# A change to a kernel

A Trainium2 kernel in raw Bass. Each change is traced through the code before it is run; then its result is given, and at the end why.

## The inputs

From the reference program:

~~~python
D_MODEL = 1024
BATCH = 1
SEQ = 256
DEPTH = 2
N_HEADS = 8
HEAD_DIM = 128
N_KV_HEADS = 2
Q_PER_KV = N_HEADS // N_KV_HEADS
ATTN_WIDTH = N_HEADS * HEAD_DIM
KV_WIDTH = N_KV_HEADS * HEAD_DIM
IDX_HEADS = 8
IDX_DIM = 64
TOPK_MAX = 256
Q_BLOCK = 128
ROPE_THETA = 500000.0
ROPE_FRACTION = 4
SSD_EXPAND = 2
SSD_INNER = SSD_EXPAND * D_MODEL
SSD_HEAD_DIM = 64
SSD_HEADS = SSD_INNER // SSD_HEAD_DIM
SSD_GROUPS = 4
SSD_HEADS_PER_GROUP = SSD_HEADS // SSD_GROUPS
SSD_STATE = 128
SSD_CONV = 4
SSD_CHUNK = 128
SSD_CONV_DIM = SSD_INNER + 2 * SSD_GROUPS * SSD_STATE
FFN_DIM = 2816
FFN_CONV = 3
NORM_EPS = 1e-6
IN_SPLITS = (ATTN_WIDTH, KV_WIDTH, KV_WIDTH, IDX_HEADS * IDX_DIM, IDX_DIM, IDX_HEADS,
             SSD_INNER, SSD_CONV_DIM, SSD_HEADS, D_MODEL, D_MODEL)
IN_COLS = (ATTN_WIDTH + 2 * KV_WIDTH + IDX_HEADS * IDX_DIM + IDX_DIM + IDX_HEADS
           + SSD_INNER + SSD_CONV_DIM + SSD_HEADS + 2 * D_MODEL)
GRID_W = 64
CTX_LEN = 256
HEAD_DIM_2 = 64
def setup_inputs(seed=0):
    out = dict(first_inputs(seed))
    for name, value in second_inputs(seed + 1).items():
        if name != "x":
            out[name + "_2"] = value
    return out
def setup_inputs(seed=0):
    import zlib
    import numpy as np
    out = dict(_drawn_inputs(seed))
    spreads = {}
    factors = {'ffn_conv_b': 2.752,
     'norm_mix_2': 2.781,
     'mla_q_norm_2': 5.552,
     'mla_kv_norm_2': 2.765,
     'gqa_q_norm_2': 8.0,
     'gqa_k_norm_2': 7.544,
     'na_rpb_2': 8.0,
     'moe_b_rg_2': 5.751,
     'moe_b_re_2': 5.723}
    for name, (base, spread) in spreads.items():
        noise = np.random.default_rng([zlib.crc32(name.encode()), seed]).standard_normal(out[name].shape)
        drawn = base * np.exp(spread * noise) if base else spread * noise
        out[name] = __import__('jax').numpy.asarray(drawn.astype(out[name].dtype))
    for name, factor in factors.items():
        out[name] = (out[name] * factor).astype(out[name].dtype)
    return out
~~~

## The kernel

This version passes the check below. Parts that the changes do not touch are left out, as marked.

~~~python
import itertools
from contextlib import ExitStack
import numpy as np
import concourse.bass as bass
from concourse import mybir
F32 = mybir.dt.float32
U32 = mybir.dt.uint32
ALU = mybir.AluOpType
ACT = mybir.ActivationFunctionType
AX = mybir.AxisListType
P = 128
D = 1024
KD = D // P
SEQ = 256
TT = SEQ // P
# ... lines 16 to 21 left out
INNER, SHD, SHEADS, GROUPS, STATE = 2048, 64, 32, 4, 128
# ... lines 23 to 41 left out
CAP = 64
PAIR = 2 * CAP
ALWAYS = (1, 0)
PC = {}
# ... lines 46 to 50 left out
PCW = _o
# ... lines 52 to 65 left out
def shape_constants():
# ... lines 67 to 95 left out
    rows = SEQ // GRID_W
# ... lines 97 to 104 left out
    where, cols, at = {}, [], 0
# ... lines 106 to 108 left out
        cols.append(np.ascontiguousarray(a, dtype=np.float32).reshape(P, w))
# ... lines 110 to 114 left out
        self.sem = ctx.enter_context(nc.semaphore(name))
        self.name = name
        self.count = 0
    def mark(self, ins, by=1):
        self.count += by
        return (self, self.count)
# ... lines 121 to 123 left out
        self.free = []
class Turn:
    def __init__(self, bufs):
        self.bufs = bufs
        self.n = 0
    def next(self):
        b = self.bufs[self.n % len(self.bufs)]
        self.n += 1
        return b
# ... lines 133 to 155 left out
    for _ in aside:
        pass
RING = 5
class Core:
    def __init__(self, nc, ctx, A, name="", like=None, slots=None):
        self.nc, self.ctx, self.A = nc, ctx, A
# ... lines 162 to 167 left out
        self.held, self.kept = None, []
        self.rest = []
        if like is None:
# ... lines 171 to 173 left out
            self.banks = Turn([Buf(ctx.enter_context(nc.psum_tensor(f"bank{i}", [P, 512], F32))) for i in range(8)])
# ... lines 175 to 178 left out
        else:
            self.waited, self.names, self.slots = dict(like.waited), like.names, slots
            self.banks, self.const, self.eps, self.early = like.banks, like.const, like.eps, None
        self.landed = [Signal(ctx, nc, f"{name}weights_landed{i}") for i in range(len(self.slots))]
        self.ident = self.c("ident")
    def sb(self, name, shape, dt=F32, ctx=None):
        self.names[0] += 1
        return (ctx or self.ctx).enter_context(self.nc.sbuf_tensor(f"{name}_{self.names[0]}", shape, dt))
# ... lines 187 to 193 stand in the diff
    def apart(self, ctx, name, ring, more):
        slots = [self.sb(f"{name}_wslot{i}", [P, 4096], ctx=ctx) for i in range(ring)] + more
        part = Core(self.nc, self.ctx, self.A, f"{name}_", self, slots)
        part.xid, part.xid_ready = self.xid, self.xid_ready
        return part
    def c(self, name):
        at, shape = CONST_AT[name]
        w = int(np.prod(shape))
        ap = self.const[:, at:at + w]
        return ap if len(shape) == 1 else ap.rearrange("p (a b) -> p a b", a=shape[0])
    def due(self, eng, *marks):
        left = []
        for m in marks:
# ... lines 207 to 214 left out
    def move(self, eng, out, in_, *deps):
        sig = self.moved.next()
        for due in self.due(eng, (sig, sig.count) if sig.count else None, *deps):
            eng.wait_ge(*due)
        return sig.mark(eng.dma_start(out, in_).then_inc(sig.sem, 16), 16)
    def flush(self, most=None):
        for _ in range(len(self.rest) if most is None else min(most, len(self.rest))):
            self.rest.pop(0)()
        while most is None and self.rest:
            self.rest.pop(0)()
    def settle(self):
        self.flush()
        marks = [(s, s.count) for s in [self.pe, self.dve, self.act, self.pool] + self.moved.bufs if s.count]
        self.settled = marks
        @self.block.tensor
        def _(e):
            for due in self.due(e, *marks):
                e.wait_ge(*due)
        @self.block.vector
        def _(e):
            for due in self.due(e, *marks):
                e.wait_ge(*due)
        @self.block.scalar
        def _(e):
            for due in self.due(e, *marks):
                e.wait_ge(*due)
        @self.block.gpsimd
        def _(e):
            for due in self.due(e, *marks):
                e.wait_ge(*due)
    def noted(self):
        self.settled = [(s, s.count) for s in (self.pe, self.dve, self.act) if s.count]
# ... lines 247 to 293 left out
        def _(v):
            self.mv = self.dve.mark(v.memset(zero, 0.0).then_inc(self.dve.sem, 1))
# ... lines 296 to 308 left out
        _, kc, n, _, _, _, _ = parts[0]
# ... lines 310 to 318 left out
        self.held = next((j for j, (k, _) in enumerate(self.plan) if k == key), None)
    def let_go(self, *deps):
        self.held = None
        for j, mark in self.kept:
# ... lines 323 to 377 left out
    def tokens_out(self, tiles, xT, n_tiles, deps, use, of=None):
        banks = [self.banks.next() for _ in range(n_tiles)]
# ... lines 380 to 426 left out
        mark = None
# ... lines 428 to 445 left out
        def _(act):
            for due in self.due(act, (self.act, self.act.count)):
                act.wait_ge(*due)
            self.act.mark(act.activation(root, zero, ACT.Sqrt).then_inc(self.act.sem, 1))
# ... lines 450 to 463 left out
    def inverse_rms(self, ctx_bufs, src, width, *deps):
        s, root = self.root_mean(ctx_bufs, src, width, *deps)
        @self.block.vector
        def _(v):
            for due in self.due(v, root):
                v.wait_ge(*due)
            self.m2 = self.dve.mark(v.reciprocal(s.t[:, 2:3], s.t[:, 1:2]).then_inc(self.dve.sem, 1))
# ... lines 471 to 474 left out
        def _(v):
            for due in self.due(v, m, *deps):
                v.wait_ge(*due)
            self.m3 = self.dve.mark(v.tensor_scalar(dst, src, inv, None, ALU.mult).then_inc(self.dve.sem, 1))
        s.free = [self.m3]
# ... lines 480 to 492 left out
        b.free = [use(b.t, m)]
# ... lines 494 to 497 left out
            def _(act):
                for due in self.due(act, *deps):
                    act.wait_ge(*due)
                self.mc = self.act.mark(act.activation(dst, src, ACT.Copy).then_inc(self.act.sem, 1))
        else:
            @self.block.vector
            def _(v):
                for due in self.due(v, *deps):
                    v.wait_ge(*due)
                self.mc = self.dve.mark(v.tensor_copy(dst, src).then_inc(self.dve.sem, 1))
# ... lines 508 to 529 left out
        a.free = b.free = [self.mr]
        return self.mr
    def attend(self, w, q, k, values, nk, bias, first, put, deps, biased=()):
# ... lines 533 to 536 left out
        def _(pe):
            for due in self.due(pe, *deps, *b.free):
                pe.wait_ge(*due)
            self.ma = self.pe.mark(pe.matmul(b.t[:, 0:nk], q, k, start=True, stop=True).then_inc(self.pe.sem, 1))
        ready = self.ma
        b.free = None
        yield
        s, st = w["prob"].next(), w["stat"].next()
        st.free, stfree = [], st.free
# ... lines 546 to 557 left out
        def _(act):
            for due in self.due(act, top, *s.free):
                act.wait_ge(*due)
            self.ma = self.act.mark(act.activation(s.t[:, 0:nk], b.t[:, 0:nk], ACT.Exp, bias=st.t[:, 0:1],
                                                   accum_out=st.t[:, 1:2]).then_inc(self.act.sem, 1))
        b.free = [self.ma]
# ... lines 564 to 575 left out
        b2.free = None
# ... lines 577 to 579 left out
        b2.free = [m]
        @self.block.vector
        def _(v):
            for due in self.due(v, exps):
                v.wait_ge(*due)
            self.ma = self.dve.mark(v.reciprocal(st.t[:, 2:3], st.t[:, 1:2]).then_inc(self.dve.sem, 1))
# ... lines 586 to 596 left out
        pt.free = [self.ma]
# ... lines 598 to 600 left out
        def _(v):
            for due in self.due(v, summed, inverse, *row.free):
                v.wait_ge(*due)
            self.ma = self.dve.mark(v.tensor_scalar(dst, b3.t[:, 0:dv], st.t[:, 2:3], None, ALU.mult)
                                    .then_inc(self.dve.sem, 1))
        scaled = self.ma
        st.free = b3.free = [scaled]
        yield
        put.finished(scaled)
    def attend_pair(self, w, q, k, values, nk, bias, first, dst, done, deps, biased=()):
# ... lines 611 to 623 left out
        st.free, stfree = [], st.free
# ... lines 625 to 662 left out
        def _(v):
            for due in self.due(v, exps[1]):
                v.wait_ge(*due)
            self.ma = self.dve.mark(v.reciprocal(st.t[:, 4:6], st.t[:, 2:4]).then_inc(self.dve.sem, 1))
# ... lines 667 to 681 left out
        st.free, summed = [self.ma], self.ma
# ... lines 683 to 687 left out
        def _(v):
            for due in self.due(v, summed, sm):
                v.wait_ge(*due)
            self.ma = self.dve.mark(v.tensor_tensor(dst, b3.t[:, 0:P], spread.t[:, :], ALU.mult).then_inc(self.dve.sem, 1))
        b3.free = spread.free = [self.ma]
        done.append(self.ma)
        yield
    def share_banks(self, w):
        bufs = self.banks.bufs
# ... lines 697 to 699 left out
        self.K, self.bufs, self.oT, self.first, self.t = K, bufs, oT, first, t
        self.per, self.width, self.done = per, width, done
        self.taken, self.marks, self.sets = 0, [], []
# ... lines 703 to 709 left out
        K = self.K
# ... lines 711 to 718 left out
        row.free = [turned]
        self.done.append(copied)
def work_buffers(K, ctx, width=D, rows=2):
# ... lines 722 to 729 left out
def plan_first(K, l):
    A = K.A
    win = A["w_in"][l]
    def ada(j):
        K.plan_tile(("ada", l, j), A["w_ada_2"][l], 0, KD, 512 * j, 512)
# ... lines 735 to 741 left out
    K.plan_tile(("dt", l), win, 0, KD, COL["dt"], SHEADS)
    for n in range(2):
        K.plan_tile(("pa", l, n), A["w_proj_attn"][l], 0, KD, 512 * n, 512)
    for n in (4, 5, 0, 1, 2, 3):
        K.plan_tile(("xbc", l, n), win, 0, KD, COL["xbc"] + 512 * n, 512)
        if n < 4:
            ada(n)
    for name, i in SSD_ORDER:
        if name == "ada":
            ada(i)
# ... lines 752 to 758 left out
    for j in (8, 9, 10):
        ada(j)
    for j in range(6):
# ... lines 762 to 764 left out
        if j == 0:
            ada(11)
    for n in range(2):
        for k, kc in enumerate((8, 8, 6)):
            K.plan_tile(("fd", l, n, k), A["ffn_w_down"][l], 1024 * k, kc, 512 * n, 512)
def rows_to_hT(K, w, x, tiles, hT, scale_cols, shift_cols, deps):
    out = []
    for t in tiles:
        xn = w["xn"].next()
        m = K.norm_rows(w, x(t), xn.t[:, :], D, *deps, *xn.free)
        out += turn_into_hT(K, xn, t, hT, scale_cols, shift_cols, m, deps)
    return out
def turn_into_hT(K, xn, t, hT, scale_cols, shift_cols, m, deps):
    out = []
    for h in range(2):
# ... lines 780 to 791 left out
                                                          ALU.mult, ALU.add).then_inc(K.dve.sem, 1))
            return K.mh
        mp, md = K.transposed([xn.t[:, (4 * h + j) * P:(4 * h + j + 1) * P] for j in range(4)], use, m)
# ... lines 795 to 801 stand in the diff
        w["ropea"], w["ropeb"] = (K.turn(ctx, n, 2, [P, 256]) for n in ("ropea", "ropeb"))
        w["prob"] = K.turn(ctx, "prob", 5, [P, SEQ])
# ... lines 804 to 864 left out
        hdeps = [*hready(0), *hready(1)]
# ... lines 866 to 897 left out
                def _(act):
                    for due in K.due(act, K.mx, *r.free):
                        act.wait_ge(*due)
                    K.my = K.act.mark(act.activation(r.t[:, :], b.t[:, 0:SEQ], ACT.Relu).then_inc(K.act.sem, 1))
# ... lines 902 to 930 left out
        K.tokens_later(("q", l, 1), xT, TT, hdeps, selecting(qs[1], 2))
        K.tokens_later(("kv", l), xT, TT, hdeps, selecting(use_kv, 1))
        gm = {}
        def use_gate(n):
            return lambda t, bank, mk: K.copy(1, gate[:, t, 512 * n:512 * n + 512], bank, mk)
        held = K.banks.bufs.pop()
        def gates():
            for n in range(2):
                yield from K.tokens_pieces(("ga", l, n), xT, TT, hdeps, use_gate(n), held, 2)
            i, wd, landed = K.take(("dt", l))
            for t in range(TT):
                @block.tensor
                def _(pe):
                    for due in K.due(pe, landed, *held.free):
                        pe.wait_ge(*due)
                    for k in range(KD):
                        ins = pe.matmul(held.t[:, 64 * t:64 * t + SHEADS], xT(k, t), wd[:, k, :], start=(k == 0), stop=(k == KD - 1))
                    K.mt = K.pe.mark(ins.then_inc(K.pe.sem, 1))
                steps.append((held.t[:, 64 * t:64 * t + SHEADS], K.mt))
# ... lines 950 to 952 left out
        steps = []
# ... lines 954 to 977 left out
        for t in range(TT):
            @block.scalar
            def _(act):
# ... lines 981 to 986 stand in the diff
                def _(v):
                    for due in K.due(v, mk, gm[t]):
                        v.wait_ge(*due)
                    K.mg = K.dve.mark(v.tensor_tensor(acc[:, t, 512 * n:512 * n + 512], bank,
                                                      gate[:, t, 512 * n:512 * n + 512], ALU.mult).then_inc(K.dve.sem, 1))
# ... lines 992 to 1098 stand in the diff
        padded = K.turn(scope, "padded", 3, [P, SEQ + CONV - 1])
        conv = K.turn(scope, "conv", 3, [P, SEQ])
        for n in (4, 5, 0, 1, 2, 3):
            def use(j, bank, mk):
# ... lines 1103 to 1105 left out
                def _(v):
                    for due in K.due(v, *pd.free):
                        v.wait_ge(*due)
                    K.ms = K.dve.mark(v.memset(pd.t[:, 0:CONV - 1], 0.0).then_inc(K.dve.sem, 1))
                m = K.copy(1, pd.t[:, CONV - 1:CONV - 1 + SEQ], bank, mk, *pd.free)
                @block.vector
                def _(v):
                    for due in K.due(v, m, K.ms, *cv.free):
                        v.wait_ge(*due)
                    for i in range(CONV):
                        tap = cols("conv_w", ch * CONV + i)
                        if i == 0:
                            ins = v.tensor_scalar(cv.t[:, :], pd.t[:, 0:SEQ], tap, cols("conv_b", ch),
# ... lines 1119 to 1127 left out
                def _(act):
                    for due in K.due(act, K.mv):
                        act.wait_ge(*due)
                    K.ml = K.act.mark(act.activation(xbcT[:, ch, :], cv.t[:, :], ACT.Silu).then_inc(K.act.sem, 1))
# ... lines 1132 to 1134 left out
            K.features_out(("xbc", l, n), lambda k: hT[:, k, 0:SEQ], SEQ, hdeps, use)
            if n < 4:
                ada.step(n)
# ... lines 1138 to 1141 left out
        for each in sets.bufs:
            each.free = [(K.act, K.act.count), (K.dve, K.dve.count)]
        normed = []
        def group(g):
# ... lines 1146 to 1154 left out
                def _(act):
                    for due in K.due(act, mk, *prev):
                        act.wait_ge(*due)
                    K.mz = K.act.mark(act.activation(zs[:, t, :], bank, ACT.Silu).then_inc(K.act.sem, 1))
# ... lines 1159 to 1169 left out
            for t in range(TT):
                def use(bank, mk):
                    @block.vector
                    def _(v):
# ... lines 1174 to 1178 left out
                        K.mv = K.dve.mark(v.tensor_tensor(hv(xdt[:, t, :]), hv(bank[:, :]), per_head(t, DTV), ALU.mult).then_inc(K.dve.sem, 1))
                    xm[t] = [K.mv]
                    if t == 0:
                        @block.vector
                        def _(v):
                            K.mv = K.dve.mark(v.tensor_tensor(hv(xdec[:, :]), hv(bank[:, :]), per_head(t, W2), ALU.mult).then_inc(K.dve.sem, 1))
# ... lines 1185 to 1190 left out
            def _(pe):
                for due in K.due(pe, bm[0], xm["dec"], *b.free):
                    pe.wait_ge(*due)
                K.mp = K.pe.mark(pe.matmul(b.t[:, :], brow[:, :], xdec[:, :], start=True, stop=True).then_inc(K.pe.sem, 1))
# ... lines 1195 to 1198 left out
            def chunk(t):
# ... lines 1200 to 1202 left out
                def _(pe):
                    for due in K.due(pe, convd[16 + g], convd[20 + g], *b.free):
                        pe.wait_ge(*due)
                    K.mp = K.pe.mark(pe.matmul(b.t[:, 0:P], BT[:, tl], CT[:, tl], start=True, stop=True).then_inc(K.pe.sem, 1))
# ... lines 1207 to 1211 left out
                for q, hs in enumerate(heads):
# ... lines 1213 to 1231 left out
                    def _(act):
                        for due in K.due(act, K.mv):
                            act.wait_ge(*due)
                        for i, h in enumerate(hs):
                            K.ml = K.act.mark(act.activation(dc.t[:, 4 * q + i, :], dc.t[:, 4 * q + i, :], ACT.Exp,
                                                             bias=dts[:, t, NCS, h:h + 1]).then_inc(K.act.sem, 1))
# ... lines 1238 to 1264 left out
                    def _(pe):
                        for due in K.due(pe, sm, *bo.free):
                            pe.wait_ge(*due)
                        K.mo = K.pe.mark(pe.matmul(bo.t[:, :], CT[:, tl], state[:, :], start=True, stop=True).then_inc(K.pe.sem, 1))
                @block.vector
                def _(v):
# ... lines 1271 to 1274 left out
                    if t == 1:
                        for due in K.due(v, m, K.mo):
                            v.wait_ge(*due)
                        m = K.dve.mark(v.tensor_tensor(hv(tm), hv(bo.t[:, :]), per_head(t, ECS), ALU.mult).then_inc(K.dve.sem, 1))
# ... lines 1279 to 1289 left out
                def use(bank, mk):
                    for j in range(4):
                        @block.vector
                        def _(v):
                            for due in K.due(v, mk):
                                v.wait_ge(*due)
                            K.mv = K.dve.mark(v.tensor_scalar(bT[:, 4 * g + j, tl], bank[:, j * P:(j + 1) * P],
                                                              cols("ssd_norm", 4 * g + j), None, ALU.mult).then_inc(K.dve.sem, 1))
                    return K.mv
                mp, md = K.transposed([y[:, j * P:(j + 1) * P] for j in range(4)], use, m)
# ... lines 1300 to 1336 left out
        merged = {}
# ... lines 1338 to 1356 left out
        (i, w, landed), bank = taken[n], K.banks.next()
# ... lines 1358 to 1366 left out
        part, mark = x[:, t, 512 * n:512 * n + 512], K.mp
        @K.block.vector
        def _(v):
            for due in K.due(v, mark):
                v.wait_ge(*due)
            K.mg = K.dve.mark(v.tensor_tensor(part, part, bank.t[:, :], ALU.add).then_inc(K.dve.sem, 1))
        bank.free = [K.mg]
# ... lines 1374 to 1382 left out
class Modulation:
    def __init__(self, K, ctx, modrows):
        self.K, self.modrows = K, modrows
        self.bias = K.sb("adabias", [P, 8, P], ctx=ctx)
        self.rows = K.turn(ctx, "adarow", 2, [P, P])
        self.read = []
    def biases(self, l, first, n):
        K, self.l, self.loaded = self.K, l, []
        @K.block.gpsimd
        def _(g):
            src = K.A["b_ada_2"][l, 512 * first:512 * (first + n)].rearrange("(j q c) -> q j c", q=P // COLS, c=P)
            for q in range(P // COLS):
                self.loaded.append(K.move(g, self.bias[COLS * q:COLS * (q + 1), 0:n, :],
                                          src[q].partition_broadcast(COLS), *self.read))
    def step(self, j):
        K, n = self.K, P // COLS
# ... lines 1399 to 1412 left out
        def _(v):
            for due in K.due(v, K.mp, *self.loaded, *r.free):
                v.wait_ge(*due)
            K.mv = K.dve.mark(v.tensor_tensor(r.t[:, :], b.t[:, 0:P], self.bias[:, j % 8, :], ALU.add)
                              .then_inc(K.dve.sem, 1))
        b.free = self.read = [K.mv]
        summed = K.mv
        @K.block.gpsimd
        def _(g):
            r.free = []
            for s in range(2):
                dst = self.modrows[self.l, j // 2, s, 512 * (j % 2):512 * (j % 2) + 512].rearrange("(q c) -> q c", c=P)
                r.free.append(K.move(g, dst, r.t[s:P:COLS, :], summed))
    def steps(self, j):
        self.step(j)
        yield
def first_ffn(K, l, x, hT, cols, merged, ada, following, second=None):
    block = K.block
    with ExitStack() as ctx:
# ... lines 1432 to 1436 left out
        normed, hdeps = {}, []
# ... lines 1438 to 1457 left out
            def _(v):
                for due in K.due(v, *pd.free):
                    v.wait_ge(*due)
                K.ms = K.dve.mark(v.memset(pd.t[:, 0:FCONV - 1], 0.0).then_inc(K.dve.sem, 1))
# ... lines 1462 to 1482 left out
                def _(act):
                    for due in K.due(act, c):
                        act.wait_ge(*due)
                    gm[j] = K.act.mark(act.activation(gates[:, j, :], gates[:, j, :], ACT.Silu).then_inc(K.act.sem, 1))
# ... lines 1487 to 1491 left out
                def _(v):
                    for due in K.due(v, c, gm[j]):
                        v.wait_ge(*due)
                    K.mv = K.dve.mark(v.tensor_tensor(actT[:, 4 * n + j, :], gates[:, j, :], d.t[:, :], ALU.mult).then_inc(K.dve.sem, 1))
# ... lines 1496 to 1507 left out
                def _(v):
                    for due in K.due(v, mk):
                        v.wait_ge(*due)
                    K.mg = K.dve.mark(v.tensor_tensor(part, part, bank, ALU.add).then_inc(K.dve.sem, 1))
# ... lines 1512 to 1520 left out
class Following:
    def __init__(self, K, x_of, hT, diag, stat, first, scale_cols, shift_cols, deps, final=None):
        self.K, self.x_of, self.hT, self.diag, self.stat, self.first, self.final = K, x_of, hT, diag, stat, first, final
# ... lines 1524 to 1526 left out
        K, self.junk = self.K, w["junk"]
# ... lines 1528 to 1530 left out
            def _(g):
                self.row = row, K.move(g, row, self.final.partition_broadcast(P), *ada.read)
# ... lines 1533 to 1535 left out
        K, x = self.K, self.x_of(t)
# ... lines 1537 to 1548 left out
        def _(v):
            for due in K.due(v, m):
                v.wait_ge(*due)
            K.mx = K.dve.mark(v.tensor_scalar(self.diag[:, t, :], K.ident, inv, None, ALU.mult).then_inc(K.dve.sem, 1))
        self.made[t] = K.mx
    def ready(self, t):
        if t in self.turned:
            return self.turned[t]
        K, u, out = self.K, t - self.first, []
        deps = self.deps()
        for h in range(2):
            b = K.banks.next()
# ... lines 1561 to 1585 left out
def first_block(K, x, xdeps, modrows):
    A, block = K.A, K.block
    K.fill(K.pm[:2])
    second = K.second = Second(K, K.ctx, x, modrows)
    with ExitStack() as ctx:
        hT = K.sb("h1T", [P, KD, SEQ], ctx=ctx)
# ... lines 1592 to 1597 stand in the diff
            def _(act):
                for due in K.due(act, K.fetched):
                    act.wait_ge(*due)
                K.ml = K.act.mark(act.activation(silu[:, :], K.early[:, 0:2 * KD], ACT.Silu).then_inc(K.act.sem, 1))
# ... lines 1602 to 1610 left out
        ada = Modulation(K, ctx, modrows)
        diag, stat = second.diag, second.stat
        for l in range(2):
            cols = lambda n, i: colt[:, l * PCW + PC[n] + i:l * PCW + PC[n] + i + 1]
            rows = lambda n: rowt[:, PR[n] + 32 * l:PR[n] + 32 * (l + 1)]
            flat = second.hT[:, :, :].rearrange("p k n -> p (k n)")
            acc = flat[:, 0:TT * D].rearrange("p (t d) -> p t d", t=TT)
            if l == 0:
                start = Following(K, lambda t: x[:, t, :], hT, diag, stat, 0, lambda k, t: K.early[:, 2 * KD + k:2 * KD + k + 1], None,
                                  lambda: [K.fetched])
                start.junk = Turn([Buf(acc[:, 0, :])])
                for t in range(TT):
                    start.arrived(t, None)
                hready = start.ready
                hready(0)
                second.load(colt)
                ada.silu_c = conditioning()
                after = lambda k, t: colt[:, PCW + PC["norm_mix"] + k:PCW + PC["norm_mix"] + k + 1]
                following = Following(K, lambda t: x[:, t, :], hT, diag, stat, 0, after, None, lambda: [])
# ... lines 1630 to 1637 stand in the diff
            first_ffn(K, l, x, hT, cols, merged, ada, following, second if l else None)
        @block.vector
        def _(v):
            for b in ada.rows.bufs:
                for due in K.due(v, *b.free):
                    v.wait_ge(*due)
        @block.scalar
        def _(act):
            for b in ada.rows.bufs:
                for due in K.due(act, *b.free):
                    act.wait_ge(*due)
# ... lines 1649 to 1679 left out
def modulation_columns(K, l, rows, both, cols, fetched, loaded):
    shift, gain = both[:, 0], both[:, 1]
    def use(bank, mk):
        @K.block.vector
        def _(v):
            for due in K.due(v, mk, *loaded):
# ... lines 1686 to 1690 left out
            for s in range(2):
                K.mg = K.dve.mark(v.scalar_tensor_tensor(out=gain[:, s, :], in0=gain[:, s, :], scalar=1.0,
                                                         in1=cols("norm_mix", 8 * l, 8), op0=ALU.add, op1=ALU.mult)
# ... lines 1694 to 1701 left out
        b.free = list(K.settled)
# ... lines 1703 to 1730 left out
def joint_attention(K, hT, hready, oT, cols, rowt, fetch_gate):
    block = K.block
    with ExitStack() as ctx:
# ... lines 1734 to 1740 left out
        flat = oT[:, :, :].rearrange("p k n -> p (k n)")
# ... lines 1742 to 1753 left out
        def use_low(width, norm, dst):
            def use(t, bank, mk):
# ... lines 1756 to 1768 left out
                def put(bk, mk2):
                    for j in range(width // P):
                        @block.vector
                        def _(v):
                            for due in K.due(v, mk2):
                                v.wait_ge(*due)
                            K.mv = K.dve.mark(v.tensor_scalar(dst[:, j, t * P:(t + 1) * P], bk[:, j * P:(j + 1) * P],
                                                              cols(norm, j, 1), None, ALU.mult).then_inc(K.dve.sem, 1))
# ... lines 1777 to 1781 left out
        def head_norm(rows, heads, norm, t, *marks):
# ... lines 1783 to 1801 left out
            def _(v):
                for due in K.due(v, K.ml):
                    v.wait_ge(*due)
                m = K.dve.mark(v.reciprocal(sm[:, 0:heads], sm[:, 8:8 + heads]).then_inc(K.dve.sem, 1))
# ... lines 1806 to 1929 left out
    K.y_dram = []
# ... lines 1931 to 1934 left out
        def _(g):
            K.move(g, K.y_dram[l][first * CAP:, :].rearrange("(b p) d -> p b d", p=CAP),
                   K.const[0:CAP, 0:D].unsqueeze(1).broadcast_to([CAP, nb - first, D]))
# ... lines 1938 to 1940 left out
    K.windows = K.nc.dram_tensor("bias_windows", [GRID_W, HC, SPAN_R, GRID_W], F32).ap()
    @K.block.gpsimd
    def _(g):
        K.spread = []
# ... lines 1945 to 1948 left out
def neighbourhood_attention(K, hT, hready, oT, spare, late, fetch_gate):
    block = K.block
    rows_n = SEQ // GRID_W
    with ExitStack() as ctx:
# ... lines 1953 to 1960 left out
        def fetch(n):
            b, marks = bias.next(), []
# ... lines 1963 to 1971 left out
        def add_window(n):
            b, marks = fetched[n]
# ... lines 1974 to 2005 left out
        hdeps = hready(2, 0)
# ... lines 2007 to 2055 left out
def run_experts(K, bufs, l, blocks, slots, h_rows, y_dram, begun=None):
# ... lines 2057 to 2060 left out
    rows_of = lambda pair: slice(CAP * (pair[0] % 2), CAP * (pair[-1] % 2) + CAP)
# ... lines 2062 to 2085 left out
        (s, mk), pr = got[i], rows_of(pairs[i])
# ... lines 2087 to 2104 left out
        s.free = [K.mp]
        turned[i] = (xt, ready)
    def widen(i):
        xt, ready = turned[i]
        a_ = hid.next()
        marks = []
# ... lines 2111 to 2127 left out
            def _(act):
                for due in K.due(act, K.mp, *g_.free):
                    act.wait_ge(*due)
                K.ml = K.act.mark(act.activation(g_.t[mine, :], bk.t[other, :], ACT.Silu).then_inc(K.act.sem, 1))
# ... lines 2132 to 2141 left out
        xt.free = [K.mp]
        hidden[i] = (a_, marks)
    def turn_hidden(i):
        (a_, marks), pr = hidden[i], rows_of(pairs[i])
# ... lines 2146 to 2153 left out
        a_.free = [K.mp]
        m = K.copy(0, at.t[:, :, pr], bk.t[:, :].rearrange("p (k t) -> p k t", k=4)[:, :, pr], K.mp, *at.free)
        bk.free = [m]
# ... lines 2157 to 2176 left out
            def _(g):
                y.free = [K.move(g, y_dram[b * CAP:(b + 1) * CAP, 512 * h:512 * h + 512], y.t[CAP * h:CAP * h + CAP, :], mm)
                          for h in range(2)]
            stored.extend(y.free)
        at.free = [K.mp]
# ... lines 2182 to 2202 left out
    def _(pe):
        for due in K.due(pe, ready):
            pe.wait_ge(*due)
    @K.block.scalar
    def _(act):
        for due in K.due(act, ready):
            act.wait_ge(*due)
    @K.block.gpsimd
    def _(g):
        for due in K.due(g, ready):
            g.wait_ge(*due)
    @K.block.sync
    def _(sp):
        for due in K.due(sp, ready):
            sp.wait_ge(*due)
# ... lines 2218 to 2230 left out
    for b, marks in kept:
        b.free = marks
class Experts:
    def __init__(self, K, l, streams, hT, modrows, rowt, octx, like=None):
        self.K, self.l, self.streams, self.hT, self.modrows, self.rowt, self.octx = K, l, streams, hT, modrows, rowt, octx
        self.tiles, self.nb = blocks_of(l)
        self.nx = self.nb - EXPERTS
        flat = hT[:, :, :].rearrange("p k n -> p (k n)")
# ... lines 2239 to 2250 left out
        self.marks = {}
# ... lines 2252 to 2258 left out
        K, l = self.K, self.l
# ... lines 2260 to 2279 left out
        self.raw.bufs[1].free = [K.mv]
        self.rows_ready = [K.mv, *got]
    def route(self, ctx, out):
        K, l, T = self.K, self.l, self.tiles
# ... lines 2284 to 2333 left out
        for _ in out:
# ... lines 2335 to 2416 left out
        flat = oh[:, :, :, :].rearrange("p t k e -> p (t k) e")
# ... lines 2418 to 2454 left out
    def weigh(self, ctx):
        K, T, nx = self.K, self.tiles, self.nx
# ... lines 2457 to 2474 left out
        K.xid_ready, K.xid = K.mx, self.xid
        @K.block.scalar
        def _(act):
            for due in K.due(act, K.md):
                act.wait_ge(*due)
            K.act.mark(act.activation(ex[:, :, :], late[:, :, :], ACT.Exp).then_inc(K.act.sem, 1))
            K.ml = K.act.mark(act.activation(dif[:, :], dif[:, :], ACT.Exp).then_inc(K.act.sem, 1))
# ... lines 2482 to 2494 left out
    def run(self, rows, gate):
        K, l = self.K, self.l
        self.yg, self.gate, self.gm = Turn([Buf(rows[:, D * i:D * (i + 1)]) for i in range(4)]), gate, []
        @K.block.gpsimd
        def _(g):
            for _, s in self.streams:
                self.gm.append(K.move(g, gate[:, s, :], self.modrows[l, MG2, s].partition_broadcast(P), *K.settled))
        with ExitStack() as ctx:
            bufs = expert_buffers(K, ctx, self.tiles)
# ... lines 2504 to 2510 left out
        for _ in range(2):
# ... lines 2512 to 2515 left out
        K, t = self.K, self.behind.pop(0)
# ... lines 2517 to 2528 left out
        K, wts = self.K, self.wts
        y0, m0 = self.ys[t][0]
        @K.block.scalar
        def _(act):
            for due in K.due(act, m0, K.mw):
                act.wait_ge(*due)
            self.scaled[t] = K.act.mark(act.activation(y0.t, y0.t, ACT.Copy, scale=wts[:, t, 0:1]).then_inc(K.act.sem, 1))
    def blend(self, t):
        K, wts = self.K, self.wts
        (y0, _), (y1, m1) = self.ys[t]
# ... lines 2539 to 2544 left out
        y1.free = [self.blended[t]]
    def finish(self, t):
        K, xt = self.K, self.x_of(t)
        (y0, _), (y1, _) = self.ys[t]
        @K.block.vector
        def _(v):
            for due in K.due(v, self.blended[t], *self.gm):
                v.wait_ge(*due)
            for due in K.due(v, K.dve.mark(v.tensor_tensor(y0.t, y0.t, self.gate[:, self.s_of(t), :], ALU.mult).then_inc(K.dve.sem, 1))):
                v.wait_ge(*due)
            K.mv = K.dve.mark(v.tensor_tensor(xt, xt, y0.t, ALU.add).then_inc(K.dve.sem, 1))
        y0.free = [K.mv]
        return K.mv, y1
def last_norm(K, x, M, row_src, ctx, out):
    row, stat = K.sb("row", [P, D], ctx=ctx), K.turn(ctx, "stat", 2, [P, 4])
    @K.block.gpsimd
    def _(g):
        K.ms = K.move(g, row[:, :], row_src.partition_broadcast(P), *K.settled)
# ... lines 2563 to 2569 left out
        mark, junk = M.finish(t)
        normed[t] = K.root_mean((Turn([junk]), stat), x[:, t, :], D, mark)
    for t in range(TT):
        xt, (st, m) = x[:, t, :], normed[t]
        @K.block.vector
        def _(v):
            for due in K.due(v, m, rm):
                v.wait_ge(*due)
            for due in K.due(v, K.dve.mark(v.reciprocal(st.t[:, 2:3], st.t[:, 1:2]).then_inc(K.dve.sem, 1))):
# ... lines 2579 to 2582 left out
        def _(g):
            stored.append(K.move(g, out[t * P:(t + 1) * P, :], xt, K.mv))
    @K.block.gpsimd
    def _(g):
        for due in K.due(g, *stored):
            g.wait_ge(*due)
    yield
class Second:
    def __init__(self, K, ctx, x, modrows):
        self.K, self.x, self.modrows = K, x, modrows
        self.hT = K.sb("hT", [P, KD, NT2 * P], ctx=ctx)
        self.colt = K.sb("cols2", [P, PDW], ctx=ctx)
        self.rowt = K.sb("rows2", [P, PRW], ctx=ctx)
        self.xc = K.sb("xc", [P, TT, D], ctx=ctx)
# ... lines 2597 to 2599 left out
        flat = self.hT[:, :, :].rearrange("p k n -> p (k n)")
        self.rows = [flat[0:4 * KD, TT * D + P * l:TT * D + P * (l + 1)] for l in range(2)]
        self.hdeps = {}
    def load(self, colt):
        K = self.K
        @K.block.gpsimd
        def _(g):
            K.move(g, colt[:, :], K.A["cols1"])
            self.loaded = [K.move(g, self.colt[:, :], K.A["cols2"]),
                           K.move(g, self.rowt[:, :], K.A["rows"].partition_broadcast(P))]
    def cols(self, n, i, c):
        return self.colt[:, PD[n] + i:PD[n] + i + c]
    def beside(self, w):
        K = self.K
# ... lines 2614 to 2635 left out
        self.rest = Following(self.K, lambda t: self.x[:, t, :], self.hT, diag, stat, 2, lambda k, t: gain()[:, 0, k:k + 1],
                              lambda k, t: shift()[:, 0, k:k + 1], lambda: self.mods[0][2], self.K.A["norm_final_w"])
# ... lines 2638 to 2640 left out
def second_block(K, x, modrows, out):
    A, block, nc = K.A, K.block, K.nc
    S = K.second
    hT, rowt, xc, cols = S.hT, S.rowt, S.xc, S.cols
    x_of = lambda t: xc[:, t, :] if t < 2 else x[:, t - 2, :]
    s_of = lambda t: 1 if t < 2 else 0
    flat = hT[:, :, :].rearrange("p k n -> p (k n)")
# ... lines 2648 to 2655 left out
                def _(g):
                    for s, row in enumerate(g1):
                        gm.append(K.move(g, row, modrows[0, MG1, s].partition_broadcast(P), read))
# ... lines 2659 to 2669 left out
        (_, m0), (_, m1) = M.ys[3]
        K.let_go(m0, m1)
        shift, gain, mdeps = S.mods[1]
        rows = Following(K, x_of, hT, diag, stat, 0, lambda k, t: gain[:, s_of(t), k:k + 1],
                         lambda k, t: shift[:, s_of(t), k:k + 1], lambda: mdeps)
# ... lines 2675 to 2707 left out
                def _(g):
                    gm.append(K.move(g, g1, modrows[1, MG1, 0].partition_broadcast(P), read))
# ... lines 2710 to 2731 left out
    rows = [f(i[n]).reshape(-1) for n in ("ssd_dt_bias", "ssd_a_log", "ssd_d", "gqa_q_norm_2", "gqa_k_norm_2")]
# ... lines 2733 to 2745 left out
def build_program(nc, A, out):
    with ExitStack() as ctx:
        K = Core(nc, ctx, A)
        x = K.sb("x", [P, TT, D])
        modrows = nc.dram_tensor("mod_rows", [2, 6, 2, D], F32).ap()
# ... lines 2751 to 2756 left out
        def _(g):
            K.pm = [K.move(g, K.const[:, :], A["constants"]),
                    K.move(g, x[:, :, :], A["x"].rearrange("(t p) d -> p t d", p=P))]
        @K.block.vector
        def _(v):
            K.pm.append(K.dve.mark(v.memset(K.eps[:, :], EPS).then_inc(K.dve.sem, 1)))
# ... lines 2763 to 2785 left out
~~~

## The check

Each version is built for the chip and then run in the instruction-level simulator with its race detector on. The run must end, and the outputs must be finite and agree with the reference within bounds. A version can fail by a data race, a semaphore race, a deadlock, NaN or inf, wrong values, a read of memory that it has not written, or a refusal by the build. The simulator fills memory that was never written with NaN and refuses most reads of bytes that still belong to an earlier tile.

## Change 1, to the kernel above

~~~diff
--- before.py
+++ after.py
@@ -187,7 +187,7 @@
     def turn(self, ctx, name, n, shape, dt=F32):
         return Turn([Buf(self.sb(f"{name}{i}", shape, dt, ctx)) for i in range(n)])
     def begin(self):
-        self.stretch = self.nc.Block()
+        self.stretch = self.nc.Block(no_gpsimd_drain=True)
         self.block = self.stretch.__enter__()
     def end(self):
         self.stretch.__exit__(None, None, None)
@@ -795,7 +795,7 @@
         xn.free = [mp]
         out.append(md)
     return out
-def first_attention(K, l, hT, hready, acc, gate):
+def first_attention(K, l, hT, hready, acc, gate, dts, rows_of):
     block = K.block
     with ExitStack() as ctx:
         w = work_buffers(K, ctx, 0, 0)
@@ -981,6 +981,8 @@
                 for due in K.due(act, (K.act, K.act.count)):
                     act.wait_ge(*due)
                 gm[t] = K.act.mark(act.activation(gate[:, t, :], gate[:, t, :], ACT.Sigmoid).then_inc(K.act.sem, 1))
+        small, held.free = step_sizes(K, dts, rows_of, steps)
+        K.banks.bufs.append(held)
         for n in range(2):
             def use(t, bank, mk):
                 @block.vector
@@ -992,107 +994,107 @@
                 return K.mg
             K.tokens_out([("pa", l, n)], lambda k, t: oT[:, k, t * P:(t + 1) * P], TT, attended, use)
         K.settle()
-    return held, steps
-def first_ssd(K, l, hT, hdeps, acc, cols, rows, ada, gate, spare, held, steps):
+    return small
+DTV, ADT, CS, NCS, ECS, W1, W2, W3 = range(8)
+def step_sizes(K, dts, rows, steps):
+    small = []
+    def use_dt(t, bank, mk):
+        d = lambda i: dts[:, t, i, :]
+        @K.block.vector
+        def _(v):
+            for due in K.due(v, mk):
+                v.wait_ge(*due)
+            m = K.dve.mark(v.tensor_tensor(d(W1), bank[:, 0:SHEADS], rows("dt_bias"), ALU.add).then_inc(K.dve.sem, 1))
+            for due in K.due(v, m):
+                v.wait_ge(*due)
+            m = K.dve.mark(v.tensor_scalar(d(W2), d(W1), -1.0, None, ALU.mult).then_inc(K.dve.sem, 1))
+            for due in K.due(v, m):
+                v.wait_ge(*due)
+            K.md = K.dve.mark(v.tensor_tensor(d(W2), d(W2), d(W1), ALU.min).then_inc(K.dve.sem, 1))
+        @K.block.scalar
+        def _(act):
+            for due in K.due(act, K.md):
+                act.wait_ge(*due)
+            m = K.act.mark(act.activation(d(W3), d(W2), ACT.Exp).then_inc(K.act.sem, 1))
+            K.me = K.act.mark(act.activation(d(NCS), rows("a_log"), ACT.Exp).then_inc(K.act.sem, 1))
+            for due in K.due(act, m):
+                act.wait_ge(*due)
+        @K.block.vector
+        def _(v):
+            for due in K.due(v, K.me):
+                v.wait_ge(*due)
+            for due in K.due(v, K.dve.mark(v.tensor_scalar(d(CS), d(W3), 1.0, None, ALU.add).then_inc(K.dve.sem, 1))):
+                v.wait_ge(*due)
+            K.mf = K.dve.mark(v.tensor_scalar(d(ECS), d(CS), -1.0, None, ALU.add).then_inc(K.dve.sem, 1))
+            for due in K.due(v, K.mf):
+                v.wait_ge(*due)
+            for due in K.due(v, K.dve.mark(v.tensor_tensor(d(ECS), d(ECS), d(W3), ALU.subtract).then_inc(K.dve.sem, 1))):
+                v.wait_ge(*due)
+            for due in K.due(v, K.dve.mark(v.reciprocal(d(W2), d(CS)).then_inc(K.dve.sem, 1))):
+                v.wait_ge(*due)
+            for due in K.due(v, K.dve.mark(v.tensor_tensor(d(ECS), d(ECS), d(W2), ALU.mult).then_inc(K.dve.sem, 1))):
+                v.wait_ge(*due)
+        @K.block.scalar
+        def _(act):
+            for due in K.due(act, K.mf, (K.dve, K.dve.count)):
+                act.wait_ge(*due)
+            K.me = K.act.mark(act.activation(d(W3), d(CS), ACT.Ln).then_inc(K.act.sem, 1))
+        @K.block.vector
+        def _(v):
+            for due in K.due(v, K.me):
+                v.wait_ge(*due)
+            for due in K.due(v, K.dve.mark(v.tensor_tensor(d(W3), d(W3), d(ECS), ALU.subtract).then_inc(K.dve.sem, 1))):
+                v.wait_ge(*due)
+            for due in K.due(v, K.dve.mark(v.tensor_scalar(d(W1), d(W1), 0.0, None, ALU.max).then_inc(K.dve.sem, 1))):
+                v.wait_ge(*due)
+            for due in K.due(v, K.dve.mark(v.tensor_tensor(d(DTV), d(W1), d(W3), ALU.add).then_inc(K.dve.sem, 1))):
+                v.wait_ge(*due)
+            K.md = K.dve.mark(v.scalar_tensor_tensor(out=d(ADT), in0=d(DTV), scalar=-1.0, in1=d(NCS),
+                                                     op0=ALU.mult, op1=ALU.mult).then_inc(K.dve.sem, 1))
+        K.rest.append(lambda m=K.md: sums(t, d, m))
+        return K.md
+    def sums(t, d, mark):
+        b = K.banks.next()
+        @K.block.tensor
+        def _(pe):
+            for due in K.due(pe, mark, *b.free):
+                pe.wait_ge(*due)
+            pe.matmul(b.t[:, 0:SHEADS], K.c("upto"), d(ADT), start=True, stop=True)
+            K.mp = K.pe.mark(pe.matmul(b.t[:, 64:64 + SHEADS], K.c("ones"), d(ADT), start=True, stop=True).then_inc(K.pe.sem, 1))
+        @K.block.vector
+        def _(v):
+            for due in K.due(v, K.mp):
+                v.wait_ge(*due)
+            K.dve.mark(v.tensor_scalar(d(NCS), b.t[:, 0:SHEADS], -1.0, None, ALU.mult).then_inc(K.dve.sem, 1))
+            m = K.dve.mark(v.tensor_copy(d(CS), b.t[:, 0:SHEADS]).then_inc(K.dve.sem, 1))
+            for due in K.due(v, m):
+                v.wait_ge(*due)
+            m = K.dve.mark(v.tensor_tensor(d(W1), b.t[:, 64:64 + SHEADS], d(CS), ALU.subtract).then_inc(K.dve.sem, 1))
+            K.mf = m
+        b.free = [K.mf]
+        @K.block.scalar
+        def _(act):
+            for due in K.due(act, K.mf):
+                act.wait_ge(*due)
+            K.act.mark(act.activation(d(ECS), d(CS), ACT.Exp).then_inc(K.act.sem, 1))
+            K.me = K.act.mark(act.activation(d(W2), d(W1), ACT.Exp).then_inc(K.act.sem, 1))
+        @K.block.vector
+        def _(v):
+            for due in K.due(v, K.me):
+                v.wait_ge(*due)
+            K.md = K.dve.mark(v.tensor_tensor(d(W2), d(W2), d(DTV), ALU.mult).then_inc(K.dve.sem, 1))
+        small.extend([K.md, K.me])
+    marks = [use_dt(t, bank, mk) for t, (bank, mk) in enumerate(steps)]
+    return small, marks
+def first_ssd(K, l, hT, hdeps, acc, cols, rows, ada, gate, spare, dts, small):
     block = K.block
     with ExitStack() as ctx:
         w = work_buffers(K, ctx, 0, 0)
         xbcT = K.sb("xbcT", [P, XCH, SEQ], ctx=ctx)
         bT = xbcT
-        dts = K.sb("dts", [P, TT, 8, SHEADS], ctx=ctx)
         decay = Turn([Buf(spare[:, HPG * P * i:HPG * P * (i + 1)].rearrange("p (e l) -> p e l", e=HPG)) for i in range(2)]
                      + K.turn(ctx, "decay", 2, [P, HPG, P]).bufs)
         xT = lambda k, t: hT[:, k, t * P:(t + 1) * P]
-        DTV, ADT, CS, NCS, ECS, W1, W2, W3 = range(8)
-        small = []
-        def use_dt(t, bank, mk):
-            d = lambda i: dts[:, t, i, :]
-            @block.vector
-            def _(v):
-                for due in K.due(v, mk):
-                    v.wait_ge(*due)
-                m = K.dve.mark(v.tensor_tensor(d(W1), bank[:, 0:SHEADS], rows("dt_bias"), ALU.add).then_inc(K.dve.sem, 1))
-                for due in K.due(v, m):
-                    v.wait_ge(*due)
-                m = K.dve.mark(v.tensor_scalar(d(W2), d(W1), -1.0, None, ALU.mult).then_inc(K.dve.sem, 1))
-                for due in K.due(v, m):
-                    v.wait_ge(*due)
-                K.md = K.dve.mark(v.tensor_tensor(d(W2), d(W2), d(W1), ALU.min).then_inc(K.dve.sem, 1))
-            @block.scalar
-            def _(act):
-                for due in K.due(act, K.md):
-                    act.wait_ge(*due)
-                m = K.act.mark(act.activation(d(W3), d(W2), ACT.Exp).then_inc(K.act.sem, 1))
-                K.me = K.act.mark(act.activation(d(NCS), rows("a_log"), ACT.Exp).then_inc(K.act.sem, 1))
-                for due in K.due(act, m):
-                    act.wait_ge(*due)
-            @block.vector
-            def _(v):
-                for due in K.due(v, K.me):
-                    v.wait_ge(*due)
-                for due in K.due(v, K.dve.mark(v.tensor_scalar(d(CS), d(W3), 1.0, None, ALU.add).then_inc(K.dve.sem, 1))):
-                    v.wait_ge(*due)
-                K.mf = K.dve.mark(v.tensor_scalar(d(ECS), d(CS), -1.0, None, ALU.add).then_inc(K.dve.sem, 1))
-                for due in K.due(v, K.mf):
-                    v.wait_ge(*due)
-                for due in K.due(v, K.dve.mark(v.tensor_tensor(d(ECS), d(ECS), d(W3), ALU.subtract).then_inc(K.dve.sem, 1))):
-                    v.wait_ge(*due)
-                for due in K.due(v, K.dve.mark(v.reciprocal(d(W2), d(CS)).then_inc(K.dve.sem, 1))):
-                    v.wait_ge(*due)
-                for due in K.due(v, K.dve.mark(v.tensor_tensor(d(ECS), d(ECS), d(W2), ALU.mult).then_inc(K.dve.sem, 1))):
-                    v.wait_ge(*due)
-            @block.scalar
-            def _(act):
-                for due in K.due(act, K.mf, (K.dve, K.dve.count)):
-                    act.wait_ge(*due)
-                K.me = K.act.mark(act.activation(d(W3), d(CS), ACT.Ln).then_inc(K.act.sem, 1))
-            @block.vector
-            def _(v):
-                for due in K.due(v, K.me):
-                    v.wait_ge(*due)
-                for due in K.due(v, K.dve.mark(v.tensor_tensor(d(W3), d(W3), d(ECS), ALU.subtract).then_inc(K.dve.sem, 1))):
-                    v.wait_ge(*due)
-                for due in K.due(v, K.dve.mark(v.tensor_scalar(d(W1), d(W1), 0.0, None, ALU.max).then_inc(K.dve.sem, 1))):
-                    v.wait_ge(*due)
-                for due in K.due(v, K.dve.mark(v.tensor_tensor(d(DTV), d(W1), d(W3), ALU.add).then_inc(K.dve.sem, 1))):
-                    v.wait_ge(*due)
-                K.md = K.dve.mark(v.scalar_tensor_tensor(out=d(ADT), in0=d(DTV), scalar=-1.0, in1=d(NCS),
-                                                         op0=ALU.mult, op1=ALU.mult).then_inc(K.dve.sem, 1))
-            K.rest.append(lambda m=K.md: sums(t, d, m))
-            return K.md
-        def sums(t, d, mark):
-            b = K.banks.next()
-            @block.tensor
-            def _(pe):
-                for due in K.due(pe, mark, *b.free):
-                    pe.wait_ge(*due)
-                pe.matmul(b.t[:, 0:SHEADS], K.c("upto"), d(ADT), start=True, stop=True)
-                K.mp = K.pe.mark(pe.matmul(b.t[:, 64:64 + SHEADS], K.c("ones"), d(ADT), start=True, stop=True).then_inc(K.pe.sem, 1))
-            @block.vector
-            def _(v):
-                for due in K.due(v, K.mp):
-                    v.wait_ge(*due)
-                K.dve.mark(v.tensor_scalar(d(NCS), b.t[:, 0:SHEADS], -1.0, None, ALU.mult).then_inc(K.dve.sem, 1))
-                m = K.dve.mark(v.tensor_copy(d(CS), b.t[:, 0:SHEADS]).then_inc(K.dve.sem, 1))
-                for due in K.due(v, m):
-                    v.wait_ge(*due)
-                m = K.dve.mark(v.tensor_tensor(d(W1), b.t[:, 64:64 + SHEADS], d(CS), ALU.subtract).then_inc(K.dve.sem, 1))
-                K.mf = m
-            b.free = [K.mf]
-            @block.scalar
-            def _(act):
-                for due in K.due(act, K.mf):
-                    act.wait_ge(*due)
-                K.act.mark(act.activation(d(ECS), d(CS), ACT.Exp).then_inc(K.act.sem, 1))
-                K.me = K.act.mark(act.activation(d(W2), d(W1), ACT.Exp).then_inc(K.act.sem, 1))
-            @block.vector
-            def _(v):
-                for due in K.due(v, K.me):
-                    v.wait_ge(*due)
-                K.md = K.dve.mark(v.tensor_tensor(d(W2), d(W2), d(DTV), ALU.mult).then_inc(K.dve.sem, 1))
-            small.extend([K.md, K.me])
-        held.free = [use_dt(t, bank, mk) for t, (bank, mk) in enumerate(steps)]
-        K.banks.bufs.append(held)
         convd = {}
         ada.biases(l, 0, 8)
         scope = ExitStack()
@@ -1592,6 +1594,7 @@
         silu = K.sb("silu_c", [P, 2 * KD], ctx=ctx)
         spread = K.sb("silu_spread", [P, KD, COLS], ctx=ctx)
         colt = K.sb("cols1", [P, 2 * PCW], ctx=ctx)
+        dts = K.sb("dts", [P, TT, 8, SHEADS], ctx=ctx)
         rowt = second.rowt
         def conditioning():
             @block.scalar
@@ -1630,8 +1633,8 @@
             else:
                 hready = following.ready
                 following = second.latent_rows(diag, stat)
-            held, steps = first_attention(K, l, hT, hready, acc, second.xc)
-            merged = first_ssd(K, l, hT, [*hready(0), *hready(1)], acc, cols, rows, ada, second.xc, flat[:, TT * D:], held, steps)
+            small = first_attention(K, l, hT, hready, acc, second.xc, dts, rows)
+            merged = first_ssd(K, l, hT, [*hready(0), *hready(1)], acc, cols, rows, ada, second.xc, flat[:, TT * D:], dts, small)
             if l == 0:
                 spread_bias(K)
                 expert_rows(K)
~~~

### Trace

1. Hunks in order.
 - `begin`: `nc.Block()` becomes `nc.Block(no_gpsimd_drain=True)`. No buffer is touched.
 - `first_attention` gains the parameters `dts` and `rows_of`.
 - After the Sigmoid loop: `small, held.free = step_sizes(K, dts, rows_of, steps)` and `K.banks.bufs.append(held)`. These touch `dts`, the `held` bank, the signals dve and act, and `K.rest`.
 - The return value becomes `small`. `use_dt` and `sums` move out of `first_ssd` into `step_sizes`, with `K.block` in place of `block`. `DTV..W3` become module names.
 - `first_ssd` loses its own `dts`, `small`, `held` and `steps`, and receives `dts` and `small`.
 - `first_block` allocates `dts` [128, 2, 8, 32] once for both layers, and both call sites change.

2. The drain flag. Does anything lean on a drain of the Pool queue at block end? The marks printed for DMAs are explicit: `move` increments `sig.sem` by 16, and `settle` waits on all of `self.moved.bufs`. `last_norm` ends with gpsimd waiting on `*stored`. The Trainium skill states that a DMA has landed only at its full semaphore count, and those waits ask for full counts. Where `begin` and `end` are called is left out, so this place stays slightly open; nothing printed fails there.

3. Names. `step_sizes` uses `K`, `dts`, `rows`, `steps` and `SHEADS`, all parameters or module constants. `first_ssd` still uses `DTV, W2, ECS, NCS`, which are now module-level and defined before any call. `small` is one list object: `sums` extends it later through the closure, and `first_attention` returns that same list after `K.settle()`, which begins with `self.flush()`. So both `sums` entries, four marks in all, are in it on return. `t` and `d` in the lambda belong to one `use_dt` call each, so t=0 and t=1 do not mix.

4. `steps` at its new reading point. Are both entries there? `gates()` yields the pieces of `("ga", l, n)`, then appends for t=0 and t=1. The driver is in left-out lines 954 to 977. The Sigmoid loop ahead of the call reads `gate[:, t, :]` in full, behind `(K.act, K.act.count)`, so the ga pieces must be traced by then. A generator run to its end, as `for _ in aside: pass` does, also delivers the dt pieces. No printed line contradicts two entries.

5. The held bank. Entry t=0 is columns 0 to 31, t=1 columns 64 to 95. PE writes both groups with `start` on the first k; the second `start` clears has_written bits, not data, and the first group is already finished, so its values stay. Could DVE read t=0 while PE writes t=1 in the same bank? `use_dt` for t=0 waits only on `steps[0]`'s mark, while t=1's eight matmuls follow. In the old place `K.settle()` put DVE behind every PE mark. In the new place, other waits must do so: the Sigmoid loop is on ACT, not DVE, and DVE's first instruction here is `for due in K.due(v, mk)` with the t=0 mark. What DVE waited on earlier in lines 954 to 977 (the attention work on later PE marks) is left out. If attention after the dt matmuls made DVE wait for later PE counts, PE's in-order completion, which the skill states for matmuls, closes it; if the dt piece is drained last, no printed wait does. This place is open.

6. The `rows` operands. `rows(n)` is `rowt[:, PR[n] + 32*l : ...]`, and `rowt = second.rowt`. Who writes it? `Second.load`: `K.move(g, self.rowt[:, :], K.A["rows"].partition_broadcast(P))`, issued from gpsimd at l=0, its mark kept in `self.loaded`. Who reads first? New `use_dt` t=0 on DVE: `tensor_tensor(d(W1), bank[:, 0:SHEADS], rows("dt_bias"), ALU.add)`, behind only `mk`, a PE mark. Then ACT: `activation(d(NCS), rows("a_log"), ACT.Exp)`, behind only `K.md`.

7. What ordered these before? The old `use_dt` ran in `first_ssd`, after `K.settle()` at the end of `first_attention`. That settle takes marks for `self.moved.bufs`, so DVE and ACT waited for every move signal, the `rowt` load included. Now the read stands before that settle.

8. Is there another ordering path at l=0? `mk` is a PE mark whose block waits `landed` (a weight signal) and `held.free`, neither tied to the move. The start of the layer uses `K.early` columns with `K.fetched`, and `conditioning` on ACT waits `K.fetched`; `load` is issued after `hready(0)`, and its marks are not in these waits. The next moves on gpsimd, in `ada.biases`, come in `first_ssd`, later. A later move on the same signal would wait for it on gpsimd, but DVE would still need a wait on that move. The printed part of `first_attention` contains no such thing; lines 804 to 864 and 902 to 930 are left out.

9. So for l=0 the DMA write of `rowt` and DVE's read of `dt_bias` (and ACT's read of `a_log`) have no printed order. In time the load probably lands long before attention ends, so values would likely be right, yet a detector asks for an order. At l=1 the settle of layer 0 has covered the load, so that trip closes.

10. `dts` across layers. Layer 1 rewrites W1 on DVE and W3, NCS on ACT. Layer 0's readers are DVE, ACT and PE, in `first_ssd` and in `step_sizes` (`sums` included). The settle of layer 0 covers the reads in `step_sizes`, and `mk`, a later PE mark on which DVE waits, covers the PE reads in `first_ssd`. ACT's last reads (Exp with bias `NCS`) come before ACT marks such as the FFN's `gm[j]`, DVE in layer 1 stands behind those marks, and ACT's rewrite waits on DVE's `K.md`. Closed.

11. Banks during the pa `tokens_out`: appending makes the Turn 8 long again. A bank may come round sooner, but `sums` waits `*b.free`, and `held.free` holds the two last `use_dt` marks, each after its bank read. Closed. Operands: DVE takes one PSUM tensor and one SBUF tensor, legal; `sums` matmuls read SBUF. Space: 2*8*32*4 = 2048 bytes per partition now live also in the attention and FFN scopes; the total cannot be formed.

12. Weighing. The leading fault is the read of `rowt` ahead of the settle that used to order its DMA: layer 0, first `use_dt`, an unordered write and read found by the race detector. The same missing settle leaves the held bank's t=0 read against t=1's matmuls, the same class. A pass would need a left-out wait on `second.loaded` before that point. The forecast is a data race.

Verdict before the run: it fails with a data race (chance of passing: 30 in 100).

### Result

The version failed with a data race.

~~~text
RaceCondition: Single-core race (core 0)
READ(rows2_7) without proper synchronization with prior op WRITE(rows2_7) that updates moved4 to 16, but this READ only waited on moved4 >= 0. The prior op is SDMA packets on SWDGE queue 0 (qPoolDynamic) engines 0,1,2,3,4,5,6,7,8,9,10,11,12,13,14,15 (#4 on engine 0).
Prior Instruction I-177 :  PL DMACopy out=[dt.float32@rows2_7_set:[[392, 128], [1, 392]]] in=[dt.float32@in_rows_set:[[0, 128], [1, 392]]] queue=qPoolDynamic mode=Copy oob_is_err=True cce_op=AluOpType.bypass single_packet=False ant_dge_precooked=False  update:S[moved4]+=16
Current Instruction I-1621 : DVE TensorTensor out=[dt.float32@dts_17_set+160:[[512, 128], [1, 32]]] in=[dt.float32@bank7_set:[[512, 128], [1, 32]], dt.float32@rows2_7_set:[[392, 128], [1, 32]]] op=AluOpType.add  update:S[vector_done]++1
~~~

## Why change 1 failed

Another version passed the same check. Against the failing version:

~~~diff
--- before.py
+++ after.py
@@ -981,7 +981,7 @@
                 for due in K.due(act, (K.act, K.act.count)):
                     act.wait_ge(*due)
                 gm[t] = K.act.mark(act.activation(gate[:, t, :], gate[:, t, :], ACT.Sigmoid).then_inc(K.act.sem, 1))
-        small, held.free = step_sizes(K, dts, rows_of, steps)
+        small, held.free = step_sizes(K, dts, rows_of, steps, K.second.loaded)
         K.banks.bufs.append(held)
         for n in range(2):
             def use(t, bank, mk):
@@ -996,13 +996,13 @@
         K.settle()
     return small
 DTV, ADT, CS, NCS, ECS, W1, W2, W3 = range(8)
-def step_sizes(K, dts, rows, steps):
+def step_sizes(K, dts, rows, steps, loaded):
     small = []
     def use_dt(t, bank, mk):
         d = lambda i: dts[:, t, i, :]
         @K.block.vector
         def _(v):
-            for due in K.due(v, mk):
+            for due in K.due(v, mk, *loaded):
                 v.wait_ge(*due)
             m = K.dve.mark(v.tensor_tensor(d(W1), bank[:, 0:SHEADS], rows("dt_bias"), ALU.add).then_inc(K.dve.sem, 1))
             for due in K.due(v, m):
@@ -1013,7 +1013,7 @@
             K.md = K.dve.mark(v.tensor_tensor(d(W2), d(W2), d(W1), ALU.min).then_inc(K.dve.sem, 1))
         @K.block.scalar
         def _(act):
-            for due in K.due(act, K.md):
+            for due in K.due(act, K.md, *loaded):
                 act.wait_ge(*due)
             m = K.act.mark(act.activation(d(W3), d(W2), ACT.Exp).then_inc(K.act.sem, 1))
             K.me = K.act.mark(act.activation(d(NCS), rows("a_log"), ACT.Exp).then_inc(K.act.sem, 1))
~~~

`Second.load` fills `rowt` with `K.move(g, self.rowt[:, :], K.A["rows"].partition_broadcast(P))`, and its mark sits only in `self.loaded`. That is I-177, which raises `moved4` to 16. The change moves `use_dt` from `first_ssd`, behind `K.settle()`, to a place ahead of that settle. The old settle made the vector and scalar engines wait on `self.moved.bufs`, so the load was covered. In the new place the first vector instruction, `tensor_tensor(d(W1), bank[:, 0:SHEADS], rows("dt_bias"), ALU.add)`, waits only for `mk`, a PE mark. The message shows exactly this: I-1621 reads `rows2_7` having waited for `moved4 >= 0`.

The repair passes `K.second.loaded` into `step_sizes` and adds `*loaded` to the vector wait and to the scalar wait ahead of `rows("a_log")`. Both marks are full DMA counts, so it cures the fault. Whether the scalar wait alone would have been demanded is not run; it would have followed the vector wait through `K.md`.

The deciding rule is the Trainium skill's DMA page: data has landed only at the full semaphore increment. By it a chip has no guarantee here either: a late load gives wrong step sizes. The load is issued far earlier, so actual harm is improbable, and was not run.

The trace in hindsight. Steps 6 to 9 decided it: writer, first reader, lost settle and missing path, the very pair in the message. One sentence of step 12 is false by the check: it counts the held bank's t=0 read against t=1's matmuls as a second fault of the same class, where step 5 had left it open, and the passing version, which adds no PE wait there, shows no such race. Step 9's guess that the load lands long before stays untested. Step 5's doubt, the t=0 read of the held bank against the t=1 matmuls, rested on left-out lines; the passing version keeps that order of reads and adds no PE wait, so the check accepts it, which says nothing about the chip. Step 2's open drain flag is likewise still in the passing version. Steps 2, 4, 5 and 8 leaned on lines not printed.

To carry over. When a block of work moves ahead of a full settle, list every operand it reads and find the wait for each writer in the new place, above all for constants loaded once by DMA whose mark was never waited on by name.
